# A change to a kernel

A Trainium2 kernel in raw Bass. Each change is traced through the code before it is run; then its result is given, and at the end why.

## The inputs

From the reference program:

~~~python
D_MODEL = 1024
BATCH = 1
SEQ = 1024
DEPTH = 1
DEC_BATCH = 8
DEC_SEQ = 4
PAST_LEN = 256
PAGE_SIZE = 128
MIX_WIDTH = D_MODEL
M_HEADS = 4
M_HEAD_DIM = MIX_WIDTH // 2 // M_HEADS
M_WIDTH = M_HEADS * M_HEAD_DIM
M_CHUNK = 64
A_HEADS = 8
A_HEAD_DIM = (MIX_WIDTH - M_WIDTH) // A_HEADS
A_WIDTH = A_HEADS * A_HEAD_DIM
IDX_HEADS = 8
IDX_DIM = 64
TOPK_MAX = 256
Q_BLOCK = 128
ROPE_THETA = 500000.0
ROT_FRACTION = 4
D_FF = -(-8 * D_MODEL // (3 * 256)) * 256
ALPHA = (2 * DEPTH) ** 0.25
BETA = (8 * DEPTH) ** -0.25
LN_EPS = 1e-5
IN_SPLITS = (M_WIDTH, M_WIDTH, M_WIDTH, M_WIDTH, M_HEADS, M_HEADS,
             A_WIDTH, A_WIDTH, A_WIDTH,
             IDX_HEADS * IDX_DIM, IDX_DIM, IDX_HEADS)
IN_DIM = sum(IN_SPLITS)
kernel_name = "hymba_mlstm_dsa_deepnorm_step"
_drawn_inputs = setup_inputs
def setup_inputs(seed: int = 0) -> dict:
    key = jax.random.key(seed)
    ks = jax.random.split(key, 24)
    n_pages = PAST_LEN // PAGE_SIZE
    n_used = DEC_BATCH * n_pages
    n_pool = n_used + n_used // 4
    nrm = lambda k, shape, scale: jax.random.normal(k, shape, jnp.float32) * scale
    f_bias = jnp.linspace(3.0, 6.0, M_HEADS, dtype=jnp.float32)
    b_gate = jnp.concatenate([nrm(ks[10], (DEPTH, M_HEADS), 0.1),
                              f_bias[None, :] + nrm(ks[11], (DEPTH, M_HEADS), 0.1)], axis=-1)
    return {
        "x_prompt": nrm(ks[0], (BATCH, SEQ, D_MODEL), 1.0),
        "x_sample": nrm(ks[1], (DEC_BATCH, DEC_SEQ, D_MODEL), 1.0),
        "cache_k": nrm(ks[2], (DEPTH, n_pool, PAGE_SIZE, A_HEADS, A_HEAD_DIM), 1.0),
        "cache_v": nrm(ks[3], (DEPTH, n_pool, PAGE_SIZE, A_HEADS, A_HEAD_DIM), 1.0),
        "cache_kidx": nrm(ks[4], (DEPTH, n_pool, PAGE_SIZE, IDX_DIM), 1.0),
        "state_C": nrm(ks[5], (DEPTH, DEC_BATCH, M_HEADS, M_HEAD_DIM, M_HEAD_DIM), 0.1),
        "state_n": nrm(ks[6], (DEPTH, DEC_BATCH, M_HEADS, M_HEAD_DIM), 0.1),
        "state_m": nrm(ks[7], (DEPTH, DEC_BATCH, M_HEADS), 1.0),
        "page_table": jax.random.permutation(ks[8], n_pool)[:n_used].reshape(DEC_BATCH, n_pages).astype(jnp.int32),
        "w_in": nrm(ks[9], (DEPTH, D_MODEL, IN_DIM), D_MODEL ** -0.5),
        "b_gate": b_gate,
        "w_out": nrm(ks[12], (DEPTH, MIX_WIDTH, D_MODEL), MIX_WIDTH ** -0.5 * BETA),
        "ln1_g": 1.0 + nrm(ks[13], (DEPTH, D_MODEL), 0.05),
        "ln1_b": nrm(ks[14], (DEPTH, D_MODEL), 0.02),
        "w_gate": nrm(ks[15], (DEPTH, D_MODEL, D_FF), D_MODEL ** -0.5),
        "w_up": nrm(ks[16], (DEPTH, D_MODEL, D_FF), D_MODEL ** -0.5),
        "w_down": nrm(ks[17], (DEPTH, D_FF, D_MODEL), D_FF ** -0.5 * BETA),
        "ln2_g": 1.0 + nrm(ks[18], (DEPTH, D_MODEL), 0.05),
        "ln2_b": nrm(ks[19], (DEPTH, D_MODEL), 0.02),
    }
def setup_inputs(seed=0):
    import zlib
    import numpy as np
    out = dict(_drawn_inputs(seed))
    spreads = {}
    factors = {'ln1_b': 2.748, 'ln2_b': 2.846}
    for name, (base, spread) in spreads.items():
        noise = np.random.default_rng([zlib.crc32(name.encode()), seed]).standard_normal(out[name].shape)
        drawn = base * np.exp(spread * noise) if base else spread * noise
        out[name] = __import__('jax').numpy.asarray(drawn.astype(out[name].dtype))
    for name, factor in factors.items():
        out[name] = (out[name] * factor).astype(out[name].dtype)
    return out
~~~

## The kernel

This version passes the check below. Parts that the changes do not touch are left out, as marked.

~~~python
import concourse.bass as bass
from concourse import mybir
from contextlib import ExitStack
F32 = mybir.dt.float32
F32R = mybir.dt.float32r
BF16 = mybir.dt.bfloat16
U8 = mybir.dt.uint8
I32 = mybir.dt.int32
ALU = mybir.AluOpType
ACT = mybir.ActivationFunctionType
P = 128
D = 1024
KD = D // P
SEQ = 1024
NB, NT = 8, 4
SMP = NB * NT
T = SEQ + SMP
TILES = SEQ // P + 1
LAST = TILES - 1
CH = T // 3
MH = 4
AH, AD = 8, 64
AW = AH * AD
PAGES = 2
PAST = PAGES * P
SC_W = PAST + SMP
TOPK, TOPK_S = 256, (PAST + NT) // 4
# ... lines 28 to 35 left out
NSM = IDX_D + 2 * MH + AH
# ... lines 37 to 39 left out
FIRST_SPARSE = TOPK // P
def rows(i):
    return SMP if i == LAST else P
def build(nc, x_prompt, x_sample, cache_k, cache_v, cache_kidx, state_C, state_n, state_m, page_table,
# ... lines 44 to 47 left out
          mv_dram, iw_dram, fm_dram):
    ctx = ExitStack()
    with ctx:
# ... lines 51 to 57 left out
        def take(n, name="buffer"):
            word = -(-top[0] // 8) * 8
            top[0] = word + n
            assert top[0] <= ARENA, top[0]
# ... lines 62 to 64 left out
        expand = sq[0:SMP, 4:6, :]
        rope = take(TILES * 32, "rope").rearrange("p (i c n) -> p i c n", c=2, n=16)
        small = take(64 + SMP * 2, "small")
        wsel_mask = small[:, 0:64].rearrange("p (g n) -> p g n", g=2)
        new_mask, new_mask_t = small[0:SMP, 64:96], small[0:SMP, 96:128]
# ... lines 70 to 72 left out
        iw = take(TILES * AH, "index_weights").rearrange("p (i h) -> p i h", h=AH)
        wcol = take(2, "sample_index_weights")
        wsel = take(2 * SMP, "sample_index_select").rearrange("p (g n) -> p g n", g=2)
# ... lines 76 to 81 left out
        scd = take(SC_W, "sample_scores")
        qbd = take(NB * 4 * SMP, "sample_queries").rearrange("p (q b n) -> p q b n", q=4, b=NB)
# ... lines 84 to 99 left out
        widths = [(i + 1) * P for i in range(TILES - 1)]
        n_sparse = LAST - FIRST_SPARSE
        score_flat = take(sum(widths[FIRST_SPARSE:]), "scores")
        score_at = top[0] - sum(widths[FIRST_SPARSE:])
        score, at = {}, 0
        for i in range(FIRST_SPARSE, TILES - 1):
            score[i] = score_flat[:, at:at + widths[i]]
            at += widths[i]
# ... lines 108 to 110 left out
        ropet = take(AH // 2 * 32, "rope_products")
# ... lines 112 to 115 left out
        assert work0 + 16 * KD <= XS0
        xs1 = put("xT_split", XS0, 2 * KD * T, F32R).rearrange("p (s k t) -> p s k t", s=2, k=KD)
        wsplit = [put(f"w_split{u}", at, 2 * KD * HALF, F32R).rearrange("p (s k n) -> p s k n", s=2, k=KD)
                  for u, at in enumerate((mixT_at, mkT_at))]
        wraw = [put(f"w_unit{u}", at, KD * HALF).rearrange("p (k n) -> p k n", k=KD)
                for u, at in enumerate((kT_at + 2048, iqT_at))]
# ... lines 122 to 128 left out
        relu = kT_flat[:, 0:4 * 512].rearrange("p (s n) -> p s n", s=4)
        relud = relu[:, 0:2, 0:SC_W]
        level = put("level", work0 + 128, 8, I32)[:, 0:n_sparse]
        level_f = level.bitcast(F32)
        flip = put("flip", work0 + 136, 8, I32)[:, 0:n_sparse]
        count = put("count", work0 + 144, 8)[:, 0:n_sparse]
        equal = put("equal", work0 + 160, SEQ, BF16)
        chosen_flat, chosen, at = put("chosen", kiT_at, sum(widths[FIRST_SPARSE:]), U8), {}, 0
        for i in range(FIRST_SPARSE, LAST):
            chosen[i] = chosen_flat[:, at:at + widths[i]]
            at += widths[i]
        running = put("running", kiT_at, SEQ)
        top[0] = work0
        v_tm = take(TILES * AW, "v").rearrange("p (i n) -> p i n", n=AW)
        work1 = top[0]
        psum = ctx.enter_context(nc.psum_tensor("bank", [P, 8 * 512], F32))
        PS = [psum[:, 512 * i:512 * i + 512] for i in range(8)]
        square_in = sem("square_in")
        const_in = sem("const_in")
        x_in = [sem(f"x_in{s}") for s in range(3)]
        x_low = sem("x_low")
        w_in_s, w_hi, w_lo = sem("w_in"), sem("w_hi"), sem("w_lo")
        wsm_in, wsm_hi, wsm_lo = sem("wsm_in"), sem("wsm_hi"), sem("wsm_lo")
        fstored = [sem(f"fstored{s}") for s in range(FST)]
        kix_in, gates_in = sem("kix_in"), sem("gates_in")
        wcol_in = sem("wcol_in")
        filled, freed = sem("filled"), sem("freed")
        roped, rope_step = sem("roped"), sem("rope_step")
        stored = [sem(f"stored{s}") for s in range(STG)]
        scored = sem("scored")
        causal_done = sem("causal_done")
        topk_step, topk_turn = sem("topk_step"), sem("topk_turn")
# ... lines 161 to 177 stand in the diff
            if i >= 2:
# ... lines 179 to 189 stand in the diff
        pos = {job: n for n, job in enumerate(jobs)}
        fm_no = {job: n for n, job in enumerate(j for j in jobs if j[0] == "fm")}
        unit_end = {}
        for n, j in enumerate(jobs):
            if j[0] == "tm" and j[1] != "ik":
                unit_end[unit_no[j[1], j[2]]] = n
            elif j[0] == "fm":
                unit_end[unit_no[j[1], j[2] // 2]] = n
        staged = [j for j in jobs if j[0] == "tm"]
        stage_no = {j: s for s, j in enumerate(staged)}
        rope_jobs = [j for j in staged if j[1] in ("iq", "ik", "ak", "aq")]
        rope_no = {j: r for r, j in enumerate(rope_jobs)}
        store_jobs = [j for j in staged if j[1] in ("ik", "ak", "av", "mv")]
        store_no, seen = {}, [0] * STG
        for j in store_jobs:
            seen[stage_no[j] % STG] += 1
            store_no[j] = seen[stage_no[j] % STG]
        idx_jobs = [j for j in jobs if j[0] == "idx"]
        idx_no = {j: r for r, j in enumerate(idx_jobs)}
        turned_into = dict(iq=iqT, ik=kiT, ak=kT, aq=qT)
        def tile_cols(i):
            return slice(i * P, i * P + rows(i))
        top[0] = work1
        masked = take(4 * SEQ, "attention_weights")
        probT = put("attention_weights_turned", iqT_at, 4 * SEQ).rearrange("p (s e j n) -> p s e j n", s=2, e=2, j=LAST)
        spread_inv = take(AW, "row_sums_spread")
        kraw_at = top[0]
        kraw = take(2 * PAGES * AW, "key_pages").rearrange("p (s j n) -> p s j n", s=2, j=PAGES)
        prob_s = take(2 * SC_W, "sample_weights").rearrange("p (g n) -> p g n", g=2)
        probT_s = take(2 * 3 * P, "sample_weights_turned").rearrange("p (g j n) -> p g j n", g=2, j=3)
        soft = take(8, "sample_softmax").rearrange("p (g n) -> p g n", g=2)
        lows = take(16, "row_minima").rearrange("p (s e c) -> p s e c", s=4, e=2)
        rowsum = take(2 * AH, "row_sums").rearrange("p (s h) -> p s h", s=2)
        rinv = take(2 * AH, "row_sums_inverted").rearrange("p (s h) -> p s h", s=2)
# ... lines 224 to 228 left out
        kT_new = put("kT_new", stage_at + 1568, 4 * SMP).rearrange("p (q n) -> p q n", q=4)
        dense01 = stage_flat[:, 0:3 * P]
        PAIRS = AH // 2
# ... lines 232 to 234 left out
        WIDE = sum(widths[i] > 512 for i, p in steps2)
        chunks = [-(-widths[i] // 512) for i, p in steps2]
# ... lines 237 to 246 left out
        def weights_slot(n, e):
            at = 2048 * (n % 2) + 1024 * e if n < WIDE else 1024 * (n % 4) + 512 * e
            return masked[:, at:at + (1024 if n < WIDE else 512)]
# ... lines 250 to 262 left out
        def pe_attention(pe):
            pe.wait_ge(freed, len(jobs))
            def scores(n):
                i, p = steps2[n]
                for c in range(chunks[n]):
# ... lines 268 to 270 left out
                    wd = min(512, widths[i] - 512 * c)
# ... lines 272 to 275 left out
            def turn(n):
# ... lines 277 to 285 left out
                if p == PAIRS - 1:
# ... lines 287 to 289 left out
                    for h in range(AH):
# ... lines 291 to 295 left out
            def free_turn_bank(t):
                if t >= 3 and turned_by_act(t - 3):
                    pe.wait_ge(att_left, act_turns(t - 3 + 1))
                elif t >= 3:
                    pe.wait_ge(att_right, t - 2 - act_turns(t - 2))
            def values(n):
# ... lines 302 to 304 left out
                done = turns_before[n] + len(turns[n])
                pe.wait_ge(att_left, act_turns(done))
                pe.wait_ge(att_right, done - act_turns(done))
# ... lines 308 to 326 left out
        def dve_attention(dve):
# ... lines 328 to 335 left out
            def mask(n):
# ... lines 337 to 341 left out
                for c in range(chunks[n]):
                    wd = min(512, widths[i] - 512 * c)
# ... lines 344 to 400 left out
        def act_attention(act):
            def weigh(n):
                i, p = steps2[n]
                o = order[i]
                for e in range(2):
# ... lines 406 to 409 left out
                    x = weights_slot(n, e)[:, 0:widths[i]]
# ... lines 411 to 440 left out
        def sp_attention(sp):
            sp.wait_ge(filled, len(jobs))
# ... lines 443 to 462 left out
        def load_page(sp, cache, b, j, dst, done):
            page = sp.value_load(ptab[0:1, b * PAGES + j:b * PAGES + j + 1], min_val=0, max_val=cache.shape[1] - 1)
            sp.dma_start(dst, cache[0, bass.ds(page, 1)].rearrange("a p h n -> (a p) (h n)")).then_inc(done, 16)
# ... lines 466 to 473 left out
        def sp_samples(sp):
            for b in (3, 2, 1, 0):
                i = min(i for i in score if sum(widths[FIRST_SPARSE:i + 1]) > b * PAGES * AW)
# ... lines 477 to 487 left out
        def pe_samples(pe):
# ... lines 489 to 510 left out
            def turn(g):
# ... lines 512 to 516 left out
                pe.transpose(PS[3][0:SMP, PAGES * P:3 * P], prob_s[:, g, PAST:SC_W], ident).then_inc(smp_turned, 1)
            def values(g):
# ... lines 519 to 526 left out
                pe.matmul(o, probT_s[0:SMP, g, 2, :], v_tm[0:SMP, LAST, :], start=False, stop=True, skip_group_check=True)\
# ... lines 528 to 542 left out
            for g in range(2):
                pe.matmul(PS[4 + g][:, 0:SC_W], expand[:, g, :], scd[0:SMP, :], start=True, stop=False, skip_group_check=True)
# ... lines 545 to 557 left out
        def act_samples(act):
# ... lines 559 to 569 left out
            def put_turned(g):
                act.wait_ge(smp_turned, g + 1)
                act.activation(probT_s[:, g, 0:2, :], PS[3][:, 0:2 * P].rearrange("p (j n) -> p j n", j=2), ACT.Copy)
                act.activation(probT_s[0:SMP, g, 2, :], PS[3][0:SMP, 2 * P:3 * P], ACT.Copy).then_inc(smp_put, 1)
# ... lines 574 to 588 left out
        def dve_samples(dve):
# ... lines 590 to 605 left out
            def take(g):
                dve.wait_ge(smp_oT, g + 1)
                for e in range(2):
                    lo, at = 64 * e, 3 * 512 + NT * e
                    src = psum[lo:lo + 64, at:at + 4 * (P + 2 * NT)].rearrange("p (q x) -> p q x", x=P + 2 * NT)[:, :, 0:P]\
                        .rearrange("p q (b y) -> p q b y", y=SMP)[:, :, :, 0:NT]
                    c = dve.tensor_copy(qT[lo:lo + 64, :, SEQ + 16 * g:SEQ + 16 * g + 16]
                                        .rearrange("p q (b t) -> p q b t", t=NT), src)
# ... lines 614 to 631 left out
        assert top[0] <= ARENA, top[0]
        assert scd_at + MH * 2 * VE <= gates_at
# ... lines 634 to 640 left out
        gls = take(MH * SMP, "state_decay_sample").rearrange("p (h t) -> p h t", h=MH)
        den = take(2 * 3 * MH, "denominator").rearrange("p (s r b e) -> p s r b e", s=2, r=3, b=2)
        assert top[0] <= work1
# ... lines 644 to 649 left out
        assert top[0] <= sample_end
# ... lines 651 to 658 left out
        mq = mixT[:, 0:MH, :]
# ... lines 660 to 679 left out
        def sp_rows(sp):
            sp.wait_ge(row_step, 3 + NB)
            sp.dma_start(m_prompt[0, 0, :].rearrange("(h n) -> h n", n=1), m_row[:, SEQ - 1:SEQ]).then_inc(m_stored, 16)
            sp.dma_start(m_sample[0].rearrange("b h -> h b"),
                         m_row[:, SEQ:T].rearrange("h (b t) -> h b t", b=NB)[:, :, NT - 1],
                         allow_slow_non_contiguous=True).then_inc(m_stored, 16)
        def sp_mlstm_loads(sp):
# ... lines 687 to 689 left out
            for n, dst in enumerate((mkT, mq)):
# ... lines 691 to 710 left out
        def dve_rows(dve):
# ... lines 712 to 728 left out
            for b in range(NB):
                c = slice(SEQ + NT * b, SEQ + NT * b + NT)
# ... lines 731 to 743 left out
            dve.tensor_tensor(g_row[:, SEQ:T].rearrange("h (c t) -> h c t", t=NT),
                              b_row[:, SEQ:T].rearrange("h (c t) -> h c t", t=NT),
                              m_prev[0:MH, LAST:LAST + NB].unsqueeze(2).to_broadcast([MH, NB, NT]), ALU.add)\
# ... lines 747 to 755 left out
        def act_columns(act):
            act.wait_ge(a_turned, 1)
            act.wait_ge(c_in, 16 * MH)
            for src, dst, func, scale in ((0, acol, ACT.Copy, 1.0), (CK * MH, emcol, ACT.Exp, -1.0)):
                act.activation(dst[:, 0:LAST, :], PS[3][:, src:src + LAST * MH].rearrange("p (c h) -> p c h", h=MH),
                               func, scale=scale)
                act.activation(dst[0:SMP, LAST, :], PS[3][0:SMP, src + LAST * MH:src + CK * MH], func, scale=scale)
# ... lines 763 to 777 left out
        def pe_mlstm(pe):
            def spread(n, part, h, j):
                if n >= SPREADS:
# ... lines 781 to 783 left out
                    elif h:
                        pe.wait_ge(cn_done, NB * h)
                elif n == SPREADS - 1:
# ... lines 787 to 789 left out
            def spread_samples():
                for part in range(2):
                    for h in range(MH):
                        mm = pe.matmul(PS[7][:, (MH * part + h) * SMP:(MH * part + h + 1) * SMP], head_row[:, h, :],
                                       (b_full, g_full)[part][:, SEQ:T], start=True, stop=True, skip_group_check=True)
                mm.then_inc(spread_ps, 1)
            def scores(n):
# ... lines 797 to 802 left out
                for h in range(MH):
                    mm = pe.matmul(PS[0][0:r, h * P:h * P + r], mkT[:, h, tile_cols(c)], mq[:, h, tile_cols(c)],
# ... lines 805 to 824 left out
            def sample_updates(h, j):
# ... lines 826 to 829 left out
                elif j == 1:
# ... lines 831 to 836 left out
            def outputs(n, e):
# ... lines 838 to 846 left out
                for i in range(2):
# ... lines 848 to 851 left out
                    if c == LAST:
                        for b in range(NB):
                            mm = pe.matmul(o, qblk[:, h, SMP * b:SMP * b + SMP], cn[:, h, b, :], start=False,
                                           stop=(b == NB - 1), skip_group_check=True)
                    elif c:
# ... lines 857 to 913 left out
        def act_mlstm(act):
# ... lines 915 to 922 left out
            def keys(n):
                c = ORD[n]
                act.wait_ge(k_ps, n + 1)
                if c == LAST:
                    act.wait_ge(ones_set, 4)
                    e = act.activation(kts[0:SMP, :, :], PS[1][0:SMP, :].rearrange("p (h n) -> p h n", h=MH), ACT.Copy)
# ... lines 929 to 964 left out
        def pool_mlstm(pool):
            pool.wait_ge(filled, len(jobs))
# ... lines 967 to 975 left out
            for h in range(MH):
                if h >= 2:
                    pool.wait_ge(us_ps, len(US) * (h - 1))
                w = wt[0:SMP, h, SEQ:T].rearrange("p (b t) -> p b t", t=NT)[:, :, NT - 1]
                pool.tensor_tensor(vblk[0:SMP, h % 2], mvx[0:SMP, LAST, h, :].unsqueeze(1).to_broadcast([SMP, NB, VE]),
                                   w.unsqueeze(2).to_broadcast([SMP, NB, VE]), ALU.mult).then_inc(vblk_done, 1)
        def dve_mlstm(dve):
# ... lines 983 to 987 left out
            def take_decays(n, h, j):
                dve.wait_ge(spread_ps, n + 1)
                dve.tensor_copy(gl[:, h, 4 * j:4 * j + 4], spread_bank(n).rearrange("p (c t) -> p c t", t=P)[:, :, P - 1])
                dve.tensor_tensor(qg[:, h, 512 * j:512 * j + 512], spread_bank(n), mq[:, h, 512 * j:512 * j + 512], ALU.mult)\
                    .then_inc(spread_taken, 1)
            def take_samples():
# ... lines 994 to 996 left out
                b = PS[7][0:SMP, 0:MH * SMP].rearrange("p (h t) -> p h t", h=MH)
                dve.tensor_tensor(wt[0:SMP, :, SEQ:T], b, new_mask_t.unsqueeze(1).to_broadcast([SMP, MH, SMP]), ALU.add)
                g = PS[7][:, MH * SMP:2 * MH * SMP].rearrange("p (h t) -> p h t", h=MH)
                for h in range(MH):
                    q = qblk[:, h, :].rearrange("p (b n) -> p b n", n=SMP + NT)[:, :, 0:NT]
                    dve.tensor_tensor(q, g[:, h, :].rearrange("p (b t) -> p b t", t=NT),
                                      mq[:, h, SEQ:T].rearrange("p (b t) -> p b t", t=NT), ALU.mult)
# ... lines 1004 to 1028 left out
            def carry_samples(h, j):
# ... lines 1030 to 1032 left out
                for b in range(lo, hi):
                    t = NT * b + NT - 1
# ... lines 1035 to 1053 left out
            def gate(n):
# ... lines 1055 to 1057 left out
                dve.tensor_tensor(mq[:, :, tile_cols(c)], PS[6].rearrange("p (h n) -> p h n", h=MH)[:, :, 0:r],
# ... lines 1059 to 1100 left out
        assert WD0 + 2 * D <= XS0 and GS1 >= 768 + KD * T and SILU0 + 3 * CH <= W0 and ST0 + 192 <= W0
        xs = put("x_split", XS0, 2 * KD * T, F32R).rearrange("p (s k t) -> p s k t", s=2, k=KD)
        gs = [put(f"gate_up_split{u}", at, 4 * KD * P, F32R).rearrange("p (s w k n) -> p s w k n", s=2, w=2, k=KD)
              for u, at in enumerate((GS0, GS1))]
# ... lines 1105 to 1117 left out
        wo = [put(f"out_weight_split{h}", at, 2 * KD * 512, F32R).rearrange("p (k s n) -> p k s n", k=KD, s=2)
              for h, at in enumerate((W0, W1))]
        wo_raw = [put(f"out_weight{h}", at, 2 * KD * 512).rearrange("p (k s n) -> p k s n", k=KD, s=2)[:, :, 1, :]
                  for h, at in enumerate((W0, W1))]
# ... lines 1122 to 1150 left out
        def sp_out(sp):
# ... lines 1152 to 1157 left out
            for dst, src in ((gain_col, ln1_g), (bias_col, ln1_b)):
                sp.dma_start(dst, src[0].rearrange("(k p) -> p k", p=P), allow_slow_non_contiguous=True)\
# ... lines 1160 to 1169 left out
        def pe_product(pe, h, i, between=None):
# ... lines 1171 to 1173 left out
            for k in range(KD):
# ... lines 1175 to 1181 left out
                if between and k == 3:
                    between()
# ... lines 1184 to 1198 left out
        def mix_low(eng, i, done):
            for j in range(2):
                k = slice(4 * j, 4 * j + 4)
                eng.wait_ge(mix_hi, 2 * i + j + 1)
                eng.tensor_tensor(mix(i, 1)[:, k, :], mixT[:, k, tile_cols(i)], mix(i, 0)[:, k, :].bitcast(F32), ALU.subtract)\
                    .then_inc(done, 1)
# ... lines 1205 to 1338 left out
        def pe_ffn(pe):
            def gate(g, u, first=False):
                pe.wait_ge(g_lo, g * 2 + (u + 2))
                for c in range(3):
# ... lines 1343 to 1347 left out
                    for w in range(2):
                        for k in range(KD):
# ... lines 1350 to 1354 left out
                            if ahead and k in (3, 7):
                                pe_x1(pe, ahead.pop(0))
# ... lines 1357 to 1431 left out
        def pool_ffn(pool):
            def low(g, u):
                pool.wait_ge(g_hi, g * 2 + (u + 1))
                pool.tensor_tensor(gs[u][:, 1], graw, gs[u][:, 0].bitcast(F32), ALU.subtract).then_inc(g_lo, 1)
# ... lines 1436 to 1439 left out
            low(0, 0)
            pool_x1(pool)
            with pool.Fori(0, GROUPS - 1) as g:
                low(g, 1)
                low(g + 1, 0)
                low_down(g)
            low(GROUPS - 1, 1)
# ... lines 1447 to 1588 left out
            pe_columns(pe)
            pe.sem_inc(gu_ps, 6)
            pe.sem_inc(d_ps, 3 * MD)
            pe_mlstm(pe)
            pe_phase5(pe)
        def act_rest(act):
            act_attention(act)
            act_samples(act)
            act_columns(act)
            act_mlstm(act)
            act_phase5(act)
        def pool_rest(pool):
            pool_mlstm(pool)
            pool_phase5(pool)
        def dve_rest(dve):
            dve_rows(dve)
            dve_attention(dve)
            dve_samples(dve)
            dve_mlstm(dve)
            dve_phase5(dve)
        block = ctx.enter_context(nc.Block())
        @block.sync
        def _(sp):
            sp.dma_start(sq, c_square).then_inc(square_in, 16)
            def load_x(i):
                if i >= 3:
                    sp.wait_ge(filled, pos["xT", i - 3, 1] + 1)
                src = x_prompt[0, i * P:(i + 1) * P, :] if i < LAST else x_sample.rearrange("b t d -> (b t) d")
                sp.dma_start(xin[0:rows(i), i % 3, :], src).then_inc(x_in[i % 3], 16)
            win = w_in[0].rearrange("(k p) n -> p k n", p=P)
            def load_w(n):
                g, u = units[n]
# ... lines 1621 to 1627 stand in the diff
            load_w(0)
            load_x(3)
            sp.dma_start(rope, c_rope).then_inc(const_in, 16)
            sp.dma_start(small, c_small).then_inc(const_in, 16)
            sp.wait_ge(zeroed, 2)
            sp.dma_start(crow[0:MH, :], c_rows).then_inc(const_in, 16)
            sp.dma_start(m_prev[0:MH, LAST:LAST + NB], state_m[0].rearrange("b h -> h b"),
                         allow_slow_non_contiguous=True).then_inc(m_in, 16)
            sp.dma_start(ptab[:, :], page_table.rearrange("(a b) n -> a (b n)", a=1)).then_inc(const_in, 16)
            sp.dma_start(gate_b[IDX_D:IDX_D + 2 * MH, 0:1], b_gate[0, :].rearrange("(h n) -> h n", n=1)).then_inc(const_in, 16)
            for i in range(4, TILES):
                load_x(i)
            for lo, first, n in ((0, IK, IDX_D), (IDX_D, MI, 2 * MH), (IDX_D + 2 * MH, IK + IDX_D, AH)):
                sp.dma_start(wsm[:, :, lo:lo + n], win[:, :, first:first + n]).then_inc(wsm_in, 16)
            load_w(1)
            load_w(2)
            sp.wait_ge(const_in, 16 * 5)
            with sp.Fori(0, NB * PAGES) as j:
                page = sp.value_load(ptab[0:1, bass.ds(j, 1)], min_val=0, max_val=cache_kidx.shape[1] - 1)
                for twin in range(2):
                    sp.dma_start(kix_flat[:, bass.ds(j * P + twin * IDX_D, IDX_D)],
                                 cache_kidx[0, bass.ds(page, 1)].rearrange("a p n -> (a p) n")).then_inc(kix_in, 16)
            def store(g, u, i):
                j = ("tm", g, u, i)
                s = stage_no[j] % STG
                if g in ("ak", "ik"):
                    sp.wait_ge(roped, rope_no[j] + 1)
                else:
                    sp.wait_ge(freed, pos[j] + 1)
                smp, prm = dict(ak=(k_sample, k_prompt), av=(v_sample, v_prompt), ik=(kidx_sample, kidx_prompt),
                                mv=(None, None))[g]
                if g == "mv":
                    dst = mv_dram[i * P:i * P + rows(i), :]
                elif i == LAST:
                    dst = smp[0].rearrange("b t h n -> (b t) (h n)") if g != "ik" else smp[0].rearrange("b t n -> (b t) n")
                else:
                    dst = prm[0, 0, i * P:(i + 1) * P]
                    if g != "ik":
                        dst = dst.rearrange("t h n -> t (h n)")
                if g == "ik":
                    w = IDX_D
                else:
                    dst, w = dst[:, HALF * u:HALF * (u + 1)], HALF
                sp.dma_start(dst, stage[0:rows(i), s, 0:w]).then_inc(stored[s], 16)
            def store_all(g, u):
                for i in range(TILES):
                    store(g, u, i)
            load_w(3)
            sp.wait_ge(freed, pos["ikf", 2] + 1)
            for w in range(2):
                sp.dma_start(gates[0:MH, w, :], gates[IDX_D + MH * w:IDX_D + MH * w + MH, 0, :]).then_inc(gates_in, 16)
            store_all("ik", 0)
            sp.dma_start(iw_dram, iw[0:SMP, LAST, :]).then_inc(wcol_in, 16)
            sp.wait_ge(wcol_in, 16)
            for b in range(NB):
                sp.dma_start(wcol[32 * (b % 4):32 * (b % 4) + 32, b // 4:b // 4 + 1],
                             iw_dram[NT * b:NT * b + NT, :].rearrange("t h -> h t"),
# ... lines 1685 to 1695 stand in the diff
                            sp.wait_ge(freed, pos["fm", g, m, c] + 1)
                            sp.dma_start(fm_dram[("mk", "mq", "mo").index(g), m, :, c * CH:(c + 1) * CH],
                                         fstage[:, f % FST, :]).then_inc(fstored[f % FST], 16)
            for s in range(STG):
                sp.wait_ge(stored[s], 16 * seen[s])
            for s in range(FST):
                sp.wait_ge(fstored[s], 16 * (len(fm_no) // FST))
            sp_rest(sp)
        @block.tensor
        def _(pe):
            pe.wait_ge(square_in, 16)
            for n, job in enumerate(jobs):
                kind = job[0]
                bank = PS[n % RING]
                if n >= RING:
                    pe.wait_ge(freed, n - RING + 1)
                    if jobs[n - RING][0] == "xT":
                        _, i, j = jobs[n - RING]
                        pe.wait_ge(x_low, 2 * i + j + 1)
                if kind == "xT":
                    _, i, j = job
                    r = rows(i)
                    if j == 0:
                        pe.wait_ge(x_in[i % 3], 16 * (i // 3 + 1))
                    for k in range(4):
                        mm = pe.transpose(bank[:, k * P:k * P + r], xin[0:r, i % 3, (4 * j + k) * P:(4 * j + k + 1) * P],
                                          ident[0:r, 0:r])
                elif kind == "tm":
                    _, g, u, i = job
                    if g == "ik":
                        pe.wait_ge(freed, pos["ikf", 2] + 1)
                        mm = pe.transpose(bank[0:rows(i), 0:NSM], kiT[0:NSM, tile_cols(i)], ident[0:NSM, 0:NSM])
# ... lines 1728 to 1736 left out
                elif kind == "ikf":
# ... lines 1738 to 1744 left out
                elif kind == "tr":
                    _, g, u, i = job
                    r = rows(i)
                    pe.wait_ge(roped, rope_no["tm", g, u, i] + 1)
                    s = stage_no["tm", g, u, i] % STG
                    for k in range(1 if g == "ik" else 2):
                        mm = pe.transpose(bank[:, k * P:k * P + r], stage[0:r, s, k * P:(k + 1) * P], ident[0:r, 0:r])
                elif kind == "idx":
                    _, i, h, c = job
                    wd = min(512, widths[i] - 512 * c)
                    if h == 0 and c == 0:
                        pe.wait_ge(freed, pos["tr", "ik", 0, i] + 1)
# ... lines 1757 to 1759 left out
                elif kind == "kxT":
# ... lines 1761 to 1765 left out
                elif kind == "idxd":
                    _, g = job
                    pe.wait_ge(freed, pos["kxT", 3] + 1)
                    for b4 in range(4):
                        b = 4 * g + b4
                        o = bank[32 * b4:32 * b4 + 32]
                        for q in range(4):
                            mm = pe.matmul(o[:, 0:PAST], qbd[:, q, b, :],
                                           kixT[:, PAGES * b:PAGES * b + PAGES, :].rearrange("p j n -> p (j n)"),
                                           start=(q == 0), stop=(q == 3), tile_position=(0, 32 * b4))
                        for q in range(4):
                            mm = pe.matmul(o[:, PAST:SC_W], qbd[:, q, b, :], kiT[:, SEQ:T],
                                           start=(q == 0), stop=(q == 3), tile_position=(0, 32 * b4))
                elif kind == "scd":
                    pe.wait_ge(freed, pos["idxd", 1] + 1)
                    pe.wait_ge(wsel_done, 2)
                    for g in range(2):
                        mm = pe.matmul(bank[0:SMP, 0:SC_W], wsel[:, g, :], relud[:, g, :], start=(g == 0), stop=(g == 1))
                elif kind == "fm":
                    _, g, m, c = job
                    n_unit = unit_no[g, m // 2]
                    pe.wait_ge(w_lo, n_unit + 1)
                    for k in range(KD):
                        for a, b in PARTS:
                            mm = pe.matmul(bank[:, 0:CH], wsplit[n_unit % 2][:, a, k, (m % 2) * P:(m % 2 + 1) * P],
                                           xs1[:, b, k, c * CH:(c + 1) * CH],
                                           start=(k == 0 and (a, b) == PARTS[0]),
                                           stop=(k == KD - 1 and (a, b) == PARTS[-1]))
                mm.then_inc(filled, 1)
            pe_rest(pe)
        @block.scalar
        def _(act):
            def high(n):
                act.wait_ge(w_in_s, 16 * (n + 1))
                if n >= 2:
                    act.wait_ge(filled, unit_end[n - 2] + 1)
# ... lines 1802 to 1808 stand in the diff
                    if unit == 1:
                        act.wait_ge(wsm_in, 48)
                        act.activation(wsm_s[:, 0], wsm, ACT.Copy).then_inc(wsm_hi, 1)
                if job == ("fm", "mq", 2, 0):
                    act_forget(act)
                if job == ("fm", "mo", 1, 0):
                    act_decay(act)
                kind = job[0]
                bank = PS[n % RING]
                if kind == "tm":
                    _, g, u, i = job
                    s = stage_no[job]
                    if s >= STG:
                        last = staged[s - STG]
                        if last[1] in ("iq", "ik", "ak", "aq"):
                            act.wait_ge(filled, pos[("tr",) + last[1:]] + 1)
                        if last in store_no:
                            act.wait_ge(stored[s % STG], 16 * store_no[last])
                if kind == "idx" and idx_no[job] >= 4:
                    act.wait_ge(scored, idx_no[job] - 3)
                act.wait_ge(filled, n + 1)
                if kind == "xT":
                    _, i, j = job
                    out = act.activation(xs1[:, 0, 4 * j:4 * j + 4, tile_cols(i)],
                                         bank[:, :].rearrange("p (k n) -> p k n", k=4)[:, :, 0:rows(i)], ACT.Copy)
                elif kind == "tm":
                    _, g, u, i = job
                    r, st = rows(i), stage[:, stage_no[job] % STG, :]
                    if g == "ik":
                        act.activation(iw[0:r, i, :], bank[0:r, NSM - AH:NSM], ACT.Copy,
                                       scale=float(AH ** -0.5 * IDX_D ** -0.5))
                        act.activation(st[0:r, IDX_D:2 * IDX_D], bank[0:r, 0:IDX_D], ACT.Copy)
# ... lines 1841 to 1843 left out
                elif kind == "ikf":
# ... lines 1845 to 1852 left out
                elif kind == "tr":
                    _, g, u, i = job
                    r = rows(i)
                    if g == "ik":
                        out = act.activation(kiT[:, tile_cols(i)], bank[:, 0:r], ACT.Copy)
                    else:
                        if g == "ak":
                            act.wait_ge(w_lo, 4)
                        if g == "aq" and i == 0:
                            act.wait_ge(filled, pos["idxd", 1] + 1)
                        if i == LAST and g in ("iq", "aq"):
                            act.wait_ge(zeroed, 1)
                            for h in range(4 * u, 4 * u + 4):
                                lo, k = 64 * (h % 2), h // 2 - 2 * u
                                act.activation(
                                    qbd[lo:lo + 64, h // 2, :, NT * h:NT * h + NT],
                                    bank[lo:lo + 64, k * P:k * P + SMP].rearrange("p (b t) -> p b t", b=NB), ACT.Copy)
                        out = act.activation(turned_into[g][:, 2 * u:2 * u + 2, tile_cols(i)],
                                             bank[:, 0:HALF].rearrange("p (k n) -> p k n", k=2)[:, :, 0:r], ACT.Copy,
                                             scale=-(AD ** -0.5) if g == "aq" else 1.0)
                elif kind == "idx":
                    _, i, h, c = job
                    wd = min(512, widths[i] - 512 * c)
                    out = act.activation(relu[:, idx_no[job] % 4, 0:wd], bank[:, 0:wd], ACT.Relu)
                elif kind == "kxT":
# ... lines 1878 to 1880 left out
                elif kind == "idxd":
                    if job[1] == 0:
                        act.wait_ge(scored, len(idx_jobs))
                    out = act.activation(relud[:, job[1], :], bank[:, 0:SC_W], ACT.Relu)
                elif kind == "scd":
                    out = act.activation(scd[0:SMP, :], bank[0:SMP, 0:SC_W], ACT.Copy)
                elif kind == "fm":
# ... lines 1888 to 1891 left out
                    out = act.activation(fstage[:, f % FST, :], bank[:, 0:CH],
                                         ACT.Sigmoid if g == "mo" else ACT.Copy,
                                         scale=float(P ** -0.5) if g == "mk" else 1.0)
# ... lines 1895 to 1897 left out
        def _(pool):
# ... lines 1899 to 1901 left out
            def rope_tile(job):
                nonlocal steps
                _, g, u, i = job
                r, hn = rows(i), 2 if g == "ik" else AH // 2
                s = stage[0:r, stage_no[job] % STG, 0:hn * AD].rearrange("p (h n) -> p h n", h=hn)
                t = ropet[0:r, 0:hn * 32].rearrange("p (h n) -> p h n", h=hn)
                cos = rope[0:r, i, 0, :].unsqueeze(1).to_broadcast([r, hn, 16])
                sin = rope[0:r, i, 1, :].unsqueeze(1).to_broadcast([r, hn, 16])
                pool.wait_ge(freed, pos[job] + 1)
                if steps:
                    pool.wait_ge(roped, steps)
                pool.tensor_tensor(t[:, :, 0:16], s[:, :, 0:16], cos, ALU.mult)
                pool.tensor_tensor(t[:, :, 16:24], s[:, :, 8:16], sin[:, :, 0:8], ALU.mult)
                pool.tensor_tensor(t[:, :, 24:32], s[:, :, 0:8], sin[:, :, 8:16], ALU.mult).then_inc(rope_step, 1)
                pool.wait_ge(rope_step, steps + 1)
                pool.tensor_tensor(s[:, :, 0:16], t[:, :, 0:16], t[:, :, 16:32], ALU.add).then_inc(roped, 1)
                steps += 1
            def low(n):
                pool.wait_ge(w_hi, n + 1)
                hi, lo = wsplit[n % 2][:, 0], wsplit[n % 2][:, 1]
                pool.tensor_tensor(lo, wraw[n >= 4], hi.bitcast(F32), ALU.subtract).then_inc(w_lo, 1)
            low(0)
            pool.memset(gates, 0.0).then_inc(zeroed, 1)
            pool.wait_ge(const_in, 16 * 5)
            for i in range(6):
                rope_tile(("tm", "iq", 0, i))
            low(1)
            pool.wait_ge(wsm_hi, 1)
            pool.tensor_tensor(wsm_s[:, 1], wsm, wsm_s[:, 0].bitcast(F32), ALU.subtract).then_inc(wsm_lo, 1)
            for job in rope_jobs[6:]:
                rope_tile(job)
                if job[3] == LAST and job[1] != "ik":
                    low(unit_no[job[1], job[2]] + 2)
                if job == ("tm", "ik", 0, LAST):
                    pool.wait_ge(wcol_in, 16 * (NB + 1))
# ... lines 1937 to 1942 stand in the diff
        @block.vector
        def _(dve):
            for n in range(2 * TILES):
                i, j = divmod(n, 2)
                job_no = pos["xT", i, j]
                dve.wait_ge(freed, job_no + 1)
                hi, lo = (xs1[:, s, 4 * j:4 * j + 4, tile_cols(i)] for s in range(2))
                dve.tensor_tensor(lo, PS[job_no % RING][:, :].rearrange("p (k n) -> p k n", k=4)[:, :, 0:rows(i)],
                                  hi.bitcast(F32), ALU.subtract).then_inc(x_low, 1)
            dve.wait_ge(square_in, 16)
            dve.wait_ge(const_in, 16 * 5)
            for job in idx_jobs:
                _, i, h, c = job
                r = idx_no[job]
                wd = min(512, widths[i] - 512 * c)
                cols = slice(512 * c, 512 * c + wd)
                dve.wait_ge(freed, pos[job] + 1)
                src = relu[:, r % 4, 0:wd]
                w = iw[:, i, h:h + 1]
                if h == 0:
                    dve.tensor_scalar(score[i][:, cols], src, w, None, ALU.mult).then_inc(scored, 1)
                else:
                    dve.wait_ge(scored, idx_no["idx", i, h - 1, c] + 1)
                    dve.scalar_tensor_tensor(out=score[i][:, cols], in0=src, scalar=w, in1=score[i][:, cols],
                                             op0=ALU.mult, op1=ALU.add).then_inc(scored, 1)
                if h == AH - 1 and 512 * c + wd == widths[i]:
                    dve.wait_ge(scored, r + 1)
                    diag = score[i][:, widths[i] - P:widths[i]]
                    dve.tensor_tensor(diag, diag, causal, ALU.add).then_inc(causal_done, 1)
            dve.wait_ge(causal_done, n_sparse)
            dve.wait_ge(freed, pos["scd",] + 1)
            sd, m8d = scd[0:SMP, :], m8[0:SMP, 24:32]
# ... lines 1975 to 2018 left out
            for n, i in enumerate(sparse):
                w, x, same, run = widths[i], score[i], equal[:, 0:widths[i]], running[:, 0:widths[i]]
# ... lines 2021 to 2032 left out
            one_more = m8[0:SMP, 0:8]
# ... lines 2034 to 2045 left out
_OUTS = [(1, SEQ, D), (NB, NT, D), (1, 1, SEQ, AH, AD), (1, 1, SEQ, AH, AD), (1, 1, SEQ, IDX_D),
         (1, 1, MH, P, P), (1, 1, MH, P), (1, 1, MH),
         (1, NB, NT, AH, AD), (1, NB, NT, AH, AD), (1, NB, NT, IDX_D), (1, NB, MH, P, P), (1, NB, MH, P), (1, NB, MH)]
_SCRATCH = [(T, 512), (SMP, AH), (3, MH, P, T)]
def shape_constants():
# ... lines 2051 to 2058 left out
    bt = np.arange(SMP)
    for g in range(2):
        square[bt, 4 + g] = ((bt // NT)[:, None] == 4 * g + (r // 32)[None, :]) & ((bt % NT)[:, None] == (r % NT)[None, :])
    half = AD // 4 // 2
    pos = np.zeros((TILES, P), f)
    pos[:LAST] = np.arange(SEQ).reshape(LAST, P)
    pos[LAST] = PAST + r % NT
    inv = f(500000.0) ** (-(np.arange(half, dtype=f) / f(half)))
    ang = pos[:, :, None] * inv
    cos, sin = np.cos(ang), np.sin(ang)
    rope = np.stack([np.concatenate([cos, cos], -1), np.concatenate([-sin, sin], -1)], 2)
    small = np.zeros((P, 64 + 2 * SMP), f)
    small[:, 0:64] = square[0:SMP, 4:6].transpose(2, 1, 0).reshape(P, 64)
    own = ((bt // NT)[:, None] == (bt // NT)[None, :]) & (bt[None, :] <= bt[:, None])
    small[0:SMP, 64:96] = np.where(own, 0, NEG)
    small[0:SMP, 96:128] = np.where(own.T, 0, NEG)
    first = np.ones(T, f)
    first[0:SEQ:P] = 0
    first[SEQ:T:NT] = 0
# ... lines 2078 to 2080 left out
def kernel(**inputs):
# ... lines 2082 to 2089 left out
    for name, a in given:
        arrays[f"in_{name}_dram"] = a
        args.append(nc.dram_tensor(f"in_{name}_dram", a.shape, _mybir.dt.from_np(a.dtype), kind="ExternalInput").ap())
    for i, shape in enumerate(_OUTS):
        args.append(nc.dram_tensor(f"out_{i}_dram", shape, F32, kind="ExternalOutput").ap())
    for i, shape in enumerate(_SCRATCH):
        args.append(nc.dram_tensor(f"scratch_{i}_dram", shape, F32, kind="Internal").ap())
# ... lines 2097 to 2099 left out
~~~

## The check

Each version is built for the chip and then run in the instruction-level simulator with its race detector on. The run must end, and the outputs must be finite and agree with the reference within bounds. A version can fail by a data race, a semaphore race, a deadlock, NaN or inf, wrong values, a read of memory that it has not written, or a refusal by the build. The simulator fills memory that was never written with NaN and refuses most reads of bytes that still belong to an earlier tile. The race detector takes semaphore waits and drains, with what follows from them, as order. Queue order serves between TensorE's matmuls and transposes, except in the row-tile case below; on another engine it does not order a compute instruction's write after an earlier compute instruction's read, whatever the distance. It also counts as data races, when nothing orders them, two engines on one PSUM bank and 32-partition quadrant, reads included; two matmuls from different row tiles of one tiling mode into one bank and quadrant; and two Pool instructions in which different Q7 cores both read or both write the same 16 partitions, the cores being counted from each operand's start partition. A wait on an engine's compute instruction covers its earlier compute instructions. Most reads of SBUF or PSUM bytes last written under another tensor's name are refused, padding included.

## Change 1, to the kernel above

~~~diff
--- before.py
+++ after.py
@@ -161,17 +161,22 @@
         zeroed = sem("zeroed")
         wsel_done = sem("wsel_done")
         masks_done = sem("masks_done")
-        big = ["iq", "ak", "aq", "av", "mv", "mk", "mq", "mo"]
+        big = ["iq", "av", "ak", "aq", "mv", "mk", "mq", "mo"]
         col = dict(iq=IQ, ak=AK, aq=AQ, av=AV, mv=MV, mk=MK, mq=MQ, mo=MO)
         units = [(g, u) for g in big for u in range(2)]
         unit_no = {unit: n for n, unit in enumerate(units)}
+        late = []
         def tm_jobs(g, u, turned):
             out = []
             for i in range(TILES):
                 out.append(("tm", g, u, i))
-                if turned and i >= 2:
+                if late:
+                    out.append(late.pop(0))
+                elif turned and i >= 2:
                     out.append(("tr", g, u, i - 2))
-            return out + ([("tr", g, u, TILES - 2), ("tr", g, u, TILES - 1)] if turned else [])
+            done = sum(j[:3] == ("tr", g, u) for j in out)
+            late.extend([("tr", g, u, i) for i in range(done, TILES)] if turned else [])
+            return out
         jobs, first_unit = [], tm_jobs("iq", 0, True)
         for i in range(TILES):
             jobs += [("xT", i, 0), ("xT", i, 1)]
@@ -179,11 +184,23 @@
                 jobs += first_unit[:2]
                 first_unit = first_unit[2:]
         jobs += first_unit + tm_jobs("iq", 1, True)
-        jobs += [("ikf", c) for c in range(3)] + tm_jobs("ik", 0, True)
+        for c in range(3):
+            jobs += [("ikf", c)] + ([late.pop(0)] if late else [])
+        between = [("tm", "av", u, i) for u in range(2) for i in range(TILES)]
+        for job in tm_jobs("ik", 0, True):
+            jobs.append(job)
+            if job[0] == "tm":
+                jobs.append(between.pop(0))
         for i in range(FIRST_SPARSE, TILES - 1):
-            jobs += [("idx", i, h, c) for h in range(AH) for c in range(-(-widths[i] // 512))]
+            for h in range(0, AH, 2):
+                for c in range(-(-widths[i] // 512)):
+                    jobs += [("idx", i, h + e, c) for e in range(2)]
+                jobs += [late.pop(0)] if late else []
+                if between and (h == 2 or i >= 5 and h == 6):
+                    jobs.append(between.pop(0))
+        assert not between and not late
         jobs += [("kxT", q) for q in range(4)] + [("idxd", g) for g in range(2)] + [("scd",)]
-        for g in ("ak", "aq", "av", "mv"):
+        for g in ("ak", "aq", "mv"):
             jobs += tm_jobs(g, 0, g in ("ak", "aq")) + tm_jobs(g, 1, g in ("ak", "aq"))
         for g in ("mk", "mq", "mo"):
             jobs += [("fm", g, m, c) for m in range(4) for c in range(3)]
@@ -1621,7 +1638,7 @@
                 if n:
                     sp.wait_ge(w_lo, n)
                 if n == 4:
-                    sp.wait_ge(filled, pos["scd",] + 1)
+                    sp.wait_ge(filled, pos[idx_jobs[-1]] + 1)
                 sp.dma_start(wraw[n >= 4], win[:, :, col[g] + HALF * u:col[g] + HALF * (u + 1)]).then_inc(w_in_s, 16)
             for i in range(3):
                 load_x(i)
@@ -1685,11 +1702,14 @@
                              allow_slow_non_contiguous=True).then_inc(wcol_in, 16)
             for n in range(2, len(units)):
                 g, u = units[n]
-                if 4 <= n + 2 < len(units):
+                if 6 <= n + 2 < len(units):
                     load_w(n + 2)
                 if g in ("ak", "av", "mv"):
                     store_all(g, u)
-                elif g != "aq":
+                if n == 3:
+                    load_w(4)
+                    load_w(5)
+                if g in ("mk", "mq", "mo"):
                     for m in range(2 * u, 2 * u + 2):
                         for c in range(3):
                             f = fm_no["fm", g, m, c]
@@ -1802,7 +1822,8 @@
                 act.activation(wsplit[n % 2][:, 0], wraw[n >= 4], ACT.Copy).then_inc(w_hi, 1)
             high_before = {6: [0], pos["tm", "iq", 0, 6]: [1]}
             for n in range(2, len(units)):
-                high_before.setdefault(unit_end[n - 2] + 1, []).append(n)
+                at = {4: pos["kxT", 0], 5: pos["tm", "ak", 0, 3]}.get(n, unit_end[n - 2] + 1)
+                high_before.setdefault(at, []).append(n)
             for n, job in enumerate(jobs):
                 for unit in high_before.get(n, ()):
                     high(unit)
@@ -1937,6 +1958,8 @@
                     for g in range(2):
                         pool.tensor_scalar(wsel[:, g, :], wsel_mask[:, g, :], wcol[:, g:g + 1], None, ALU.mult)\
                             .then_inc(wsel_done, 1)
+                    low(4)
+                    low(5)
             for n in range(unit_no["aq", 1] + 3, len(units)):
                 low(n)
             pool_rest(pool)
~~~

### Trace

**Step 1, the hunks.**
- Hunk 1: `big` becomes iq, av, ak, aq, mv, mk, mq, mo, so `unit_no` changes. A list `late` carries the last two "tr" jobs of a turned unit into later jobs.
- Hunk 2: leftover "tr" jobs go among "ikf" and "idx"; av tiles go among the "ik" and "idx" jobs; "idx" runs heads in pairs; av leaves the later list. Banks follow `n % RING`, stage slots follow `stage_no`.
- Hunk 3: `load_w(4)` waits for the last "idx" job instead of "scd". It touches `wraw[1]` at `iqT_at`.
- Hunk 4: SP issues `load_w(4)` and `load_w(5)` after the av stores.
- Hunk 5: ACT splits unit 4 at `pos["kxT", 0]` and unit 5 at `pos["tm", "ak", 0, 3]`. It touches `w_hi`, `wsplit`.
- Hunk 6: Pool runs `low(4)` and `low(5)` after the last "ik" tile. It touches `w_lo`.

**Step 2, unit numbers.** iq is 0 and 1, av 2 and 3, ak 4 and 5, aq 6 and 7, mv 8 and 9, mk 10 and 11, mq 12 and 13, mo 14 and 15. Pool's rope loop calls `low(unit_no[...] + 2)` at each LAST tile except ik: iq gives 2 and 3, ak gives 6 and 7, aq gives 8 and 9. The final loop starts at `unit_no["aq", 1] + 3`, which is 10. With the new 4 and 5, every number occurs once and in order. The count closes.

**Step 3, the job list.** For iq 0, `late` is empty, so the list is tm0, tm1, tm2, tr0, and so on to tm8, tr6; tr7 and tr8 go to `late`. In iq 1, tm0 and tm1 are followed by those two, then tm2 by its own tr0; its tr7 and tr8 again are late and follow ikf 0 and ikf 1. The ik tiles alternate with av 0 tiles; ik's tr7 and tr8 go after the first two head pairs of i=2. For av 1, i=2, 3 and 4 take one tile each and i=5, 6 and 7 take two each: nine tiles. Both lists end empty, so `assert not between and not late` holds.

**Step 4, does pairing heads break the score sums?** For i=4 the order is (h0,c0), (h1,c0), (h0,c1), (h1,c1). DVE waits `scored` at `idx_no["idx", i, h - 1, c] + 1`, taken from the new order, and the h−1 job always precedes. The causal add happens at h=7 in the last chunk, the last job of that tile, after `dve.wait_ge(scored, r + 1)`. The relu slot is guarded by `act.wait_ge(scored, idx_no[job] - 3)`. This holds.

**Step 5, may `wraw[1]` be overwritten before "scd"?** The queries in `iqT` feed "idx"; the printed "idxd" reads `qbd`, `kixT` and `kiT`, and "scd" reads `wsel` and `relud`. The wait on `pos[idx_jobs[-1]] + 1` orders the DMA after the last "idx" job; the Trainium skill's TensorE page says matmuls complete in program order. The placement of `kixT` is left out, so its bytes cannot be compared. No fault is visible here.

**Step 6, loads of units 4 and 5.** SP's n=2 and n=3 trips store av 0 and av 1, then call `load_w(4)`, which needs `w_lo` 4 and the idx jobs. Pool's `low(3)` comes after iq 1's last rope, well before. `load_w(5)` needs `w_lo` 5, that is `low(4)`. ACT reaches `pos["kxT", 0]`, runs `high(4)` after `w_in_s` 80 and `filled` past av 0's last tile, and `w_hi` becomes 5. Pool, already past ik's last rope and `wcol_in`, then runs `low(4)`. So far this chain moves, provided the stage slots allow it.

**Step 7, can the stage slots allow it?** SP stores all nine ik tiles before any av tile, while staged tiles alternate ik0, av0, ik1, av1. With ik at staged number 18+2i and av 0 at 19+2i, the slot of av 0 tile 0 is asked for again at 19+STG. ACT then waits `stored` for it, and SP will not store it until ik 8, staged number 34, is roped. If 19+STG is at most 34, that is STG at most 15, ACT stops for ever. The value of `STG` is left out, so this stays conditional.

**Step 8, `low(5)` against `high(5)`.** Pool's order is fixed: after `("tm", "ik", 0, LAST)` come `low(4)`, `low(5)`, and only then the next rope tile, `("tm", "ak", 0, 0)`. `low(5)` begins with `pool.wait_ge(w_hi, n + 1)`, so it needs `w_hi` 6. The sixth increment is the one at the end of `high(5)`, which ACT runs just before job `("tm", "ak", 0, 3)`.

What lies before that job? At ak 0 `late` is empty, so the list reads tm0, tm1, tm2, tr0, tm3. The "tr" of tile 0 therefore precedes `high(5)` on ACT, and ACT handles it with `act.wait_ge(filled, n + 1)`.

PE fills that "tr" only after `pe.wait_ge(roped, rope_no["tm", g, u, i] + 1)`. Nine iq 0, nine iq 1 and nine ik tiles come first, so `rope_no` is 27 and the wait is for 28. `roped` stands at 27, and the 28th increment belongs to the rope tile that Pool has queued behind `low(5)`.

The circle is Pool at `low(5)` waiting for `w_hi` 6, ACT at tr0 waiting for `filled`, PE at tr0 waiting for `roped` 28, and Pool.

**Step 9, can anything open the circle?** `w_hi` is raised only inside `high`, whose calls come from `high_before`. Unit 5's entry is exactly `pos["tm", "ak", 0, 3]`, and units 6 and above are later. `roped` is raised only in `rope_tile`, on Pool. The two "tr" waits have no other source, and no bank count or timing changes them. The circle stands on every schedule.

**Step 10, the rest.** The ACT wait `act.wait_ge(w_lo, 4)` before ak's turned writes still covers the last use of `wraw[0]`, unit 3. `high(4)` waits for unit 2's end and `high(5)` for unit 3's, so `wsplit` is not overwritten early. SP beyond `load_w(5)` is blocked at `load_w(6)`, which needs `w_lo` 6, also held by Pool.

**Step 11, weighing.** The circle of step 8 is certain and needs no unseen line; the slot wait of step 7 would stop the run sooner, with the same kind of failure. No race or bad value was found on the way. The forecast is that the run stops with Pool, ACT and PE waiting on each other, at the first turned ak tile at the latest.

Verdict before the run: it deadlocks (chance of passing: 3 in 100).

### Result

The version deadlocked.

~~~text
DeadlockException: Deadlock detected!
simulate(): machine quiescent with 6 timeline(s) still parked — deadlock:
  Core 0: ACT waits for SP, SP waits for PL, PL waits for ACT.
  The program has branches, so an instruction said to be still to come may never run.
  Core 0: ACT is stuck at I-10251 (EventSemaphore, just before kernel.py:1864): stored3 (Sem128) is 0 and must be >= 16. SP I-266 (DMACopy, kernel.py:1688) would add 16, but comes 13 instructions after I-248, where SP is stuck; 7 more instructions would add to it.
  Core 0: SP is stuck at I-248 (DMACopy, kernel.py:1688): roped (Sem123) is 23 and must be >= 24. PL I-12006 (TensorTensor, kernel.py:1938) would add 1, but comes 4 instructions after I-12001, where PL is stuck; 39 more instructions would add to it.
  Core 0: PL is stuck at I-12001 (EventSemaphore, just before kernel.py:1934): freed (Sem122) is 68 and must be >= 71. ACT I-10252 (Activation, kernel.py:1864) would add 1, but comes 1 instruction after I-10251, where ACT is stuck; 237 more instructions would add to it.
  Core 0: DVE is stuck at I-12497 (TensorScalarPtr, kernel.py:1986): freed (Sem122) is 68 and must be >= 83. ACT I-10252 (Activation, kernel.py:1864) would add 1, but comes 1 instruction after I-10251, where ACT is stuck; 237 more instructions would add to it.
  Core 0: PE is stuck at I-2044 (EventSemaphore, just before kernel.py:1754): freed (Sem122) is 68 and must be >= 69. ACT I-10252 (Activation, kernel.py:1864) would add 1, but comes 1 instruction after I-10251, where ACT is stuck; 237 more instructions would add to it.
~~~

## Trying a fix

Step 7: ACT lacks `stored3` 16 at av 0 tile 4, staged 27; SP wants `roped` 24 for ik 5 before storing av 0 tile 0, staged 19, so `STG` is 8. Stores must follow staging order. Step 8's circle needs `high(5)` before ak's first "tr".

~~~diff
--- before.py
+++ after.py
@@ -1694,5 +1694,7 @@
             for w in range(2):
                 sp.dma_start(gates[0:MH, w, :], gates[IDX_D + MH * w:IDX_D + MH * w + MH, 0, :]).then_inc(gates_in, 16)
-            store_all("ik", 0)
+            for i in range(TILES):
+                store("ik", 0, i)
+                store("av", 0, i)
             sp.dma_start(iw_dram, iw[0:SMP, LAST, :]).then_inc(wcol_in, 16)
             sp.wait_ge(wcol_in, 16)
@@ -1705,5 +1707,5 @@
                 if 6 <= n + 2 < len(units):
                     load_w(n + 2)
-                if g in ("ak", "av", "mv"):
+                if g in ("ak", "mv") or n == 3:
                     store_all(g, u)
                 if n == 3:
@@ -1823,5 +1825,5 @@
             high_before = {6: [0], pos["tm", "iq", 0, 6]: [1]}
             for n in range(2, len(units)):
-                at = {4: pos["kxT", 0], 5: pos["tm", "ak", 0, 3]}.get(n, unit_end[n - 2] + 1)
+                at = {4: pos["kxT", 0], 5: pos["tm", "ak", 0, 2]}.get(n, unit_end[n - 2] + 1)
                 high_before.setdefault(at, []).append(n)
             for n, job in enumerate(jobs):
~~~

SP now frees each slot in the order ACT claims it, and stores av 0 only once. ACT reaches `high(5)` before tile 2, ahead of "tr" 0, with `load_w(5)` needing only `low(4)`; Pool can then rope ak 0. The main risk is hidden: the early `load_w(4)` may overwrite something live in `wraw[1]`, such as `kixT`, whose place is left out. The later waits close on paper, so passing is more likely than not. Chance of passing: 77 in 100.

The patched version passed the check.

The pass confirms that storing ik and av 0 in staging order ends the slot wait; it was not run on a chip. The patch cures the fault. Step 8's circle was never run, so moving `high(5)` is not proven separately. The `wcol` loads now stand behind av 0's last store, and `high(5)` comes one tile sooner. "Needing only `low(4)`" is too narrow: `load_w(5)` also queues behind av 1's stores and `load_w(4)`. "Stores must follow staging order" is too strict: the two orders may differ as far as the number of slots allows, and with 16 slots or more this wait would not have closed.

## Why change 1 failed

Each engine and SP work through their queues in order. ACT, at av 0 tile 4, waits for the store of av 0 tile 0, which held the same slot. SP has that store queued behind all nine ik stores and waits for Pool to rope ik 5. Pool waits for ACT to write ik 5, which comes after av 0 tile 4 in ACT's queue. With 8 slots, ACT has to reuse av 0's first slot before it has written the ik tiles that SP stores first. Before the change av was staged after ak, in SP's storing order, and no `low` stood ahead of the rope tiles its own increment needed. A chip would hang too, since these are real semaphore waits.

The trace in hindsight. The message's circle is not the one ranked first. Step 7 left the slot wait conditional because `STG` is left out, and the run stopped there; step 11 did say that it "would stop the run sooner". Slot 3 fits `STG` 8, within the bound of 15. Step 8's circle holds in the printed code but was not reached, and the patched version does not have it. Step 5's doubt about `kixT` was not reached by the failing run; the patched version keeps the same wait and passed. Step 11's forecast named Pool, ACT and PE, while the message's circle is ACT, SP and Pool. Step 7 decides the case and holds; step 8 holds as a second circle behind it.

To carry over. When jobs sharing a ring of staging slots are interleaved, check, with the number of slots, that no reuse of a slot waits for a store queued behind work that needs that reuse first; storing in staging order is the simple way. Check too that no moved wait on an in-order queue stands ahead of work that the increment it waits for needs.
